# A change to a kernel

A Trainium2 kernel in raw Bass. Each change is traced through the code before it is run; then its result is given, and at the end why.

## The inputs

From the reference program:

~~~python
D_MODEL = 1024
BATCH = 1
SEQ = 512
DEPTH = 1
HG_WIDTH = D_MODEL // 2
HG_HEAD_DIM = 128
HG_HEADS = HG_WIDTH // HG_HEAD_DIM
ML_WIDTH = D_MODEL - HG_WIDTH
ML_V_DIM = 128
ML_HEADS = ML_WIDTH // ML_V_DIM
ML_QK_DIM = ML_V_DIM // 2
D_MIX = HG_WIDTH + ML_WIDTH
CONV_WIDTH = 4
D_FF = 2816
CHUNK = 64
EPS = 1e-6
SPLIT_SIZES = (HG_WIDTH, HG_WIDTH, HG_WIDTH, HG_WIDTH,
               ML_HEADS * ML_QK_DIM, ML_HEADS * ML_QK_DIM,
               ML_WIDTH, ML_WIDTH,
               ML_HEADS, ML_HEADS)
D_IN = 4 * HG_WIDTH + 2 * ML_HEADS * ML_QK_DIM + 2 * ML_WIDTH + 2 * ML_HEADS
PLE_DIM = 256
FFN_RES_WEIGHT = 0.5
NORM_EPS = 1e-6
Q_BLOCK = 128
MLA_HEADS = 8
MLA_NOPE = 64
MLA_ROPE = 32
MLA_QK = MLA_NOPE + MLA_ROPE
MLA_V = 64
Q_LORA = 384
KV_LORA = 256
ROPE_BASE = 10000.0
SB_HEADS = 8
SB_HEAD_DIM = 64
SB_WIDTH = SB_HEADS * SB_HEAD_DIM
MLA_WIDTH = MLA_HEADS * MLA_V
COL_CQ = Q_LORA
COL_CKV = KV_LORA
COL_KROPE = MLA_ROPE
COL_SB = 3 * SB_WIDTH
def setup_inputs(seed=0):
    out = dict(first_inputs(seed))
    for name, value in second_inputs(seed + 1).items():
        if name != "x":
            out[name + "_2"] = value
    return out
def setup_inputs(seed=0):
    import zlib
    import numpy as np
    out = dict(_drawn_inputs(seed))
    spreads = {}
    factors = {'conv_b': 4.801,
     'ffn1_norm_2': 8.0,
     'mix_norm_2': 8.0,
     'q_latent_norm_2': 8.0,
     'kv_latent_norm_2': 8.0,
     'q_head_norm_2': 8.0,
     'k_head_norm_2': 8.0,
     'ffn2_norm_2': 23.198,
     'ple_norm_2': 64.0,
     'p_2': 2.772,
     'w_ple_gate_2': 4.148,
     'w_ple_proj_2': 2.77}
    for name, (base, spread) in spreads.items():
        noise = np.random.default_rng([zlib.crc32(name.encode()), seed]).standard_normal(out[name].shape)
        drawn = base * np.exp(spread * noise) if base else spread * noise
        out[name] = __import__('jax').numpy.asarray(drawn.astype(out[name].dtype))
    for name, factor in factors.items():
        out[name] = (out[name] * factor).astype(out[name].dtype)
    return out
~~~

## The kernel

This version passes the check below. Parts that the changes do not touch are left out, as marked.

~~~python
import numpy as np
import concourse.bass as bass
from concourse import mybir
from concourse.alu_op_type import AluOpType as ALU
F32 = mybir.dt.float32
F32R = mybir.dt.float32r
I32 = mybir.dt.int32
U32 = mybir.dt.uint32
BF16 = mybir.dt.bfloat16
ACT = mybir.ActivationFunctionType
AX = mybir.AxisListType
P = 128
T = 512
NT = T // P
D = 1024
KD = D // P
DFF = 2816
KF = DFF // P
EPS = 1e-6
HEADS = 4
DK = 128
CH = 64
NC = T // CH
ML_QK = 64
CONV = 4
AH = 8
NOPE, ROPE, QK, HV = 64, 32, 96, 64
KCQ, KCKV = 3, 2
HALF = KF // 2
SLOT = 1152
RAW, PAIR = 3, 3
NEVER = -1e30
C_ID, C_ONE, C_LE, C_LT, C_NSUF, C_NONE, C_NGT, C_NGE, C_LEVEL = (i * P for i in range(9))
LEVELS = (1, 2, 4, 8, 16, 32)
C_RESET = C_LEVEL + len(LEVELS) * P
C_SEL = C_RESET + T
C_FREQ = C_SEL + HEADS * P
N_CONST = C_FREQ + ROPE // 2
PARAMS = {}
_n = 0
for _name, _w in (("norm_pre", 3 * KD), ("conv_w", CONV * HEADS), ("conv_b", HEADS),
                  ("lb", 2 * HEADS), ("hgrn_norm", HEADS), ("mlstm_norm", HEADS), ("ffn1_norm", KD),
                  ("mix_norm", KD), ("q_latent", KCQ), ("kv_latent", KCKV), ("ffn2_norm", KD), ("ple_norm", KD)):
    PARAMS[_name] = _n
    _n += _w
N_PARAM = _n
CAUSAL = [(i, i * P, P, i * P) for i in range(NT)] + [(0, P, 3 * P, T), (2, 3 * P, P, T + 3 * P), (1, 2 * P, 2 * P, 2 * T)]
N_CAUSAL = 2 * T + 2 * P
def causal_column(i, j):
    if i == j:
        return i * P
    return next(c + j * P - t0 for (n, t0, w, c) in CAUSAL[NT:] if n == i)
SUMMED = [(T, P, 0, 1), (T + P, 2 * T, P, 2), (T + P, 2 * P, T + P, 2), (T + 2 * P, 3 * P, 0, 2),
          (2 * T, 2 * P, T + P, 2), (2 * T + P, 3 * P, 0, 1)]
ROWS = [(3, 0), (2, T), (0, T + 3 * P), (1, 2 * T)]
GATE_AT = 18
LATENT_AT = KF - 2 * (KCQ + KCKV)
LO_AT = 12
FIRST = [4, 5, 6, 7, 0, 1, 2, 3]
FILL = [8, 9, 10, 11, 16, 17, 18, 19, 28, 20, 21, 22, 23, 12, 13, 14, 15, 24, 25, 26, 27]
MIX_ORDER = FIRST + FILL
CHUNKS = ([("ffn1_in", i) for i in range(2 * KF)] + [("ffn1_out", i) for i in range(KF)]
# ... lines 63 to 69 stand in the diff
NUMBER = {c: n for n, c in enumerate(CHUNKS)}
NORM = {name: n + 1 for n, name in enumerate(("hg", "ml", "ql", "kl"))}
SPREAD = {name: n + 1 for n, name in enumerate(
    [f"hg{h}" for h in range(HEADS)] + [f"ml{h}" for h in range(HEADS)])}
FFN_IN = ("ffn1_in", "ffn2_in", "ffn3_in", "ffn4_in")
FFN_OUT = ("ffn1_out", "ffn2_out", "ffn3_out", "ffn4_out")
CHUNK_BANK = (4, 5, 6, 7)
OUT_BANK = (4, 6, 0, 2)
TURN_BANK = (4, 0)
FEATURES = (0, 2, 1, 3, 4, 6, 5, 7)
TAIL = 3
ML_CAUSAL = [(0, 0, T, 0), (1, P, 3 * P, T), (3, 3 * P, P, T + 3 * P), (2, 2 * P, 2 * P, 2 * T)]
ML_BASE = {i: c for i, _, _, c in ML_CAUSAL}
LAST_OUT = [("ffn1_out", KF - 1), ("mix_out", KD - 1), ("ffn2_out", KF - 1), ("ffn3_out", KF - 1), ("proj_out", KD - 1),
            ("ffn4_out", KF - 1)]
OUT_FACTOR = (0.5, 1.0, 0.5, 0.5, 1.0, 0.5)
LATE = (0, 2, 3, 4, 5, 6)
class Box:
    def __init__(self, nc, a, out):
        self.nc, self.a, self.out = nc, a, out
        at = (nc.sbuf_base + 63) // 64 * 64
        def place(name, cols, dt, offset):
            return nc.alloc_sbuf_tensor_at(name, [P, cols], dt, offset=offset)
        self.const = place("const", N_CONST, F32, at); at += N_CONST * 4 + (-N_CONST * 4) % 64
        self.param = place("param", N_PARAM, F32, at); at += N_PARAM * 4 + (-N_PARAM * 4) % 64
        self.misc = place("misc", 256, F32, at); at += 1024
        self.x = place("x", KD * T, F32, at); at += KD * T * 4
        self.raw, self.hi, self.lo = [], [], []
        for s in range(RAW):
            self.raw.append(place(f"w_raw{s}", SLOT, F32, at)); at += SLOT * 4
        for s in range(PAIR):
            self.hi.append(place(f"w_hi{s}", SLOT, F32R, at)); at += SLOT * 4
            self.lo.append(place(f"w_lo{s}", SLOT, F32R, at)); at += SLOT * 4
        self.split_sums = [place(f"split_sums{s}", N_CAUSAL, F32R, at + (s - PAIR) * 2 * SLOT * 4) for s in range(PAIR)]
        scratch_at = at
        self.sc = [place(f"scratch{i}", T, F32, at + i * T * 4) for i in range(7)]
        at += 7 * T * 4
        self.scf = place("scratch_f32", 7 * T, F32, scratch_at)
        self.junk = place("junk", D, BF16, scratch_at)
        self.post = place("post_gain", D, F32, scratch_at + 5 * T * 4)
        self.sums_lhs = place("sums_lhs", 2 * P, F32R, scratch_at + 6 * T * 4)
        self.diag = place("diag", NT * P, F32, at); at += NT * P * 4
        self.spare = place("spare", T, F32, at); at += T * 4
        self.uhi = place("u_hi", KD * T, F32R, at)
        self.ulo = place("u_lo", KD * T, F32R, at + KD * T * 4)
        self.uf = place("u_f32", 2 * KD * T, F32, at)
        at += 2 * KD * T * 4
        self.hhi = place("hidden_hi", KF * T, F32R, at)
        self.hlo = place("hidden_lo", KF * T, F32R, at + KF * T * 4)
        self.big = place("work", 2 * KF * T, F32, at)
        self.psum = nc.alloc_psum_tensor("psum", [P, 8 * T], F32)
        self.ps = [self.psum[:, b * T:(b + 1) * T] for b in range(8)]
        self.y_ss, self.y_r, self.x_ss, self.x_r = (self.misc[:, NT * n:NT * (n + 1)] for n in range(4))
        self.half = self.misc[:, 16:16 + NT]
        self.eps = self.misc[:, 252:253], self.misc[:, 253:254]
        sem = nc.alloc_semaphore
        self.ident_loaded, self.param_loaded, self.consts_loaded = sem("ident_loaded"), sem("param_loaded"), sem("consts_loaded")
        self.x_loaded = [sem(f"x{t}_loaded") for t in range(NT)]
        self.bias_loaded, self.positions_loaded = sem("bias_loaded"), sem("positions_loaded")
        self.gains_loaded, self.p_loaded, self.stored = sem("gains_loaded"), sem("p_loaded"), sem("stored")
        self.w_landed = [sem(f"w_landed{s}") for s in range(RAW)]
        self.w_split, self.w_used = sem("w_split"), sem("w_used")
        self.post_loaded, self.y_ready, self.y_squared, self.y_root = sem("post_loaded"), sem("y_ready"), sem("y_squared"), sem("y_root")
        self.t_done, self.x_updated, self.x_squared, self.x_root = sem("t_done"), sem("x_updated"), sem("x_squared"), sem("x_root")
        self.eps_set, self.x_inv, self.y_inv = sem("eps_set"), sem("x_inv"), sem("y_inv")
        self.x_diag, self.x_turned, self.u_hi, self.u_lo = sem("x_diag"), sem("x_turned"), sem("u_hi_done"), sem("u_lo_done")
        self.factor_root, self.factor_inv, self.factor_half = sem("factor_root"), sem("factor_inv"), sem("factor_half")
        self.factor_spread, self.factor_copied = sem("factor_spread"), sem("factor_copied")
        self.norm_var, self.norm_root, self.norm_inv = sem("norm_var"), sem("norm_root"), sem("norm_inv")
        self.diag_done, self.spread_done = sem("diag_done"), sem("spread_done")
        self.gate_scaled, self.silu_done, self.multiplied = sem("gate_scaled"), sem("silu_done"), sem("multiplied")
        self.hid_hi, self.hid_lo = sem("hid_hi"), sem("hid_lo")
        self.proj_scaled = sem("proj_scaled")
        self.pair_hi, self.pair_lo, self.last_lo = sem("pair_hi"), sem("pair_lo"), sem("last_lo")
        self.qf_taken, self.filled, self.gates_done = sem("qf_taken"), sem("filled"), sem("gates_done")
        self.lb_step, self.lb_exp, self.k_done, self.logf_done = sem("lb_step"), sem("lb_exp"), sem("k_done"), sem("logf_done")
        self.s_zero, self.g_done, self.ends_done = sem("s_zero"), sem("g_done"), sem("ends_done")
        self.expo_in, self.expo, self.level_mul = sem("expo_in"), sem("expo"), sem("level_mul")
        self.scored, self.kept = sem("scored"), sem("kept")
        self.turned, self.turned_copied = sem("turned"), sem("turned_copied")
# ... lines 150 to 162 left out
        self.up_done, self.head_sq, self.head_summed = sem("up_done"), sem("head_sq"), sem("head_summed")
        self.head_root, self.head_inv, self.head_normed = sem("head_root"), sem("head_inv"), sem("head_normed")
        self.head_rot, self.head_roped = sem("head_rot"), sem("head_roped")
        self.head_turned, self.head_copied, self.v_copied = sem("head_turned"), sem("head_copied"), sem("v_copied")
# ... lines 167 to 184 left out
    def pair(self, name, i):
        n = NUMBER[name, i]
# ... lines 187 to 197 left out
def wait_factors(k, eng, s):
    eng.wait_ge(k.factor_inv, LATE.index(s) + 1)
def wait_stream(k, eng, s, i):
    if s:
        eng.wait_ge(k.x_updated, NT * (s - 1) + i + 1)
    else:
        eng.wait_ge(k.x_loaded[i], 16)
def out_tile(k, i):
    return k.psum[:, OUT_BANK[i] * T:(OUT_BANK[i] + 2) * T]
def wait_out(k, eng, st, i):
    if i < NT - 1:
        eng.wait_ge(k.y_ready, 3 * st + i + 1)
    else:
        eng.wait_ge(k.w_used, NUMBER[LAST_OUT[st]] + 1)
def wait_out_taken(k, eng, st, i):
    eng.wait_ge(k.x_updated, NT * st + i + 1)
# ... lines 214 to 219 left out
def wait_filled(k, eng, tile_number):
    eng.wait_ge(k.filled, FILL.index(tile_number) + 1)
# ... lines 222 to 236 left out
def pool_split(k, n):
# ... lines 238 to 242 left out
    if n >= PAIR:
        pool.wait_ge(k.w_used, n - PAIR + 1)
# ... lines 245 to 260 left out
def gpsimd_program(k):
    pool = k.nc.gpsimd
    spare = NUMBER["branch", 0] + 1
# ... lines 264 to 272 left out
def pe_dense(k, name, i, bank):
# ... lines 274 to 278 left out
    m.then_inc(k.w_used, 1)
def pe_dense_half(k, s, name, i, bank, p):
# ... lines 281 to 289 left out
    if p:
        m.then_inc(k.w_used, 1)
# ... lines 292 to 333 left out
def pe_out(k, st, name, count, xhi, xlo, ready, free, order):
    pe = k.nc.tensor
    for kk in range(count - TAIL):
# ... lines 337 to 344 left out
        m.then_inc(k.w_used, 1)
    tail = list(range(count - TAIL, count))
    steps = [(0, tail[:-1]), (1, tail[:-1]), (0, tail[-1:]), (1, tail[-1:]), (2, tail), (3, tail)]
    for step, (i, part) in enumerate(steps):
        for kk in part:
# ... lines 350 to 355 left out
            if i == NT - 1:
                m.then_inc(k.w_used, 1)
# ... lines 358 to 552 left out
    spreads("hg")
    fill(23)
    pe.wait_ge(k.hd_normed, HEADS)
    wait_filled(k, pe, 23)
    pe_turn(k, g.mv_in, 0, 4 * NT)
    fill(12)
    logits(0)
    fill(13)
    values(0)
    logits(1)
    fill(14)
    values(1)
    pe_head_sums(k, HEADS)
    logits(2)
    fill(15)
    values(2)
    pe_head_sums(k, HEADS + 1)
    logits(3)
    fill(24)
    values(3)
    pe_head_sums(k, HEADS + 2)
    fill(25)
    pe_head_sums(k, HEADS + 3)
    fill(26)
    fill(27)
    spreads("ml")
    def ready(kk):
        pe.wait_ge(k.pair_lo, kk + 1)
    def free(i):
        if i == 0:
            wait_filled(k, pe, FILL[-1])
        elif i == 1:
            pe.wait_ge(k.hd_copied, 2 * HEADS)
            pe.wait_ge(k.norm_var, NORM["ml"])
        else:
            pe.wait_ge(k.hd_normed, HEADS + 2 * i - 2)
    pe_out(k, 1, "mix_out", KD, g.hi, g.lo, ready, free, range(NT))
def pe_head_sums(k, n):
    pe = k.nc.tensor
    pe.wait_ge(k.hd_sq, n + 1)
    c = n % HEADS * NT
    for i in range(NT):
        m = pe.matmul(k.ps[7][:, c + i:c + i + 1], (k.sc[0], k.sc[6])[n % 2][:, i * P:(i + 1) * P], k.cst(C_ONE, 1), start=True, stop=True)
    m.then_inc(k.hd_summed, 1)
LAT_HI = lambda k, t: tile(k.hlo, LATENT_AT + t)
LAT_LO = lambda k, t: tile(k.hlo, LATENT_AT + KCQ + KCKV + t)
ROPE_ROWS = slice(NOPE, QK)
def pe_attention_mixer(k):
    pe = k.nc.tensor
    pe_enter(k, 4, "proj_in")
    for i in range(2, 34):
        if i >= 4:
            pe.wait_ge(k.proj_scaled, i - 3)
        pe_dense(k, "proj_in", i, CHUNK_BANK[i % 4])
        if i == 8:
            pe_latent_sums(k, 0, KCQ, 0)
        elif i == 11:
            pe_turn_key_rope(k)
        elif i == 18:
            pe_latent_sums(k, KCQ, KCKV, 1)
        elif i == 26:
            pe.wait_ge(k.norm_var, NORM["kl"])
            pe.wait_ge(k.kr_step, 1)
            pe_turn(k, k.big[:, 14 * T:18 * T], 0, 4 * NT)
    pe_make_heads(k)
    pe_attend(k)
    pe_merge(k)
def pe_latent_sums(k, first, count, bank):
    pe = k.nc.tensor
    for t in range(count):
        pe.wait_ge(k.lat_sq, first + t + 1)
        pe.matmul(k.ps[bank], k.cst(C_ONE), k.sc[1 + t % 2][:, :], start=t == 0, stop=t == count - 1).then_inc(k.lat_summed, 1)
def pe_turn_key_rope(k):
    pe = k.nc.tensor
    pe.wait_ge(k.proj_scaled, KCQ + KCKV + 1)
    x = tile(k.big, KCQ + KCKV)[ROPE_ROWS, :]
    for i in range(NT):
        m = pe.transpose(k.ps[2][:, i * ROPE:(i + 1) * ROPE], x[:, i * P:(i + 1) * P], k.const[ROPE_ROWS, C_ID + NOPE:C_ID + QK])
    m.then_inc(k.kr_turned, 1)
UNITS = 16
# ... lines 633 to 639 stand in the diff
        self.normed = QK if self.is_q else NOPE
        self.bank = k.ps[u % 4][:, 0:4 * self.width]
        self.heads = self.bank.rearrange("p (h c) -> p h c", c=self.width)
        self.sq = k.sc[u % 2][:, 0:4 * self.normed]
        self.x = k.sc[2 + u % 3][:, 0:4 * QK]
        self.x3 = self.x.rearrange("p (h c) -> p h c", c=QK)
        self.rot = [k.sc[6][:, n * P:(n + 1) * P].rearrange("p (h c) -> p h c", c=ROPE) for n in range(2)]
        self.r = k.misc[:, 32 + 4 * u:36 + 4 * u]
        self.turned = k.ps[4 + u % 4][0:QK, :].rearrange("p (h t) -> p h t", t=P)
        self.turned_bank = k.ps[4 + u % 4]
        at = (0 if self.is_q else KD * T) + self.g * 4 * T
        self.out = k.uf[0:QK, at:at + 4 * T].rearrange("p (h t) -> p h t", t=T)[:, :, self.i * P:(self.i + 1) * P]
# ... lines 652 to 661 stand in the diff
    if U.i == 0:
        pe.wait_ge(k.w_split, 2 * n + 2)
    if u >= 4:
        pe.wait_ge(k.head_normed, u - 3)
    tokens = slice(U.i * P, (U.i + 1) * P)
    for t in range(U.tiles):
        c = slice(t * 4 * U.width, (t + 1) * 4 * U.width)
        xhi, xlo = LAT_HI(k, U.first + t)[:, tokens], LAT_LO(k, U.first + t)[:, tokens]
        pe.matmul(U.bank, xhi, hi[:, c], start=t == 0, stop=False)
        pe.matmul(U.bank, xhi, lo[:, c], start=False, stop=False)
        m = pe.matmul(U.bank, xlo, hi[:, c], start=False, stop=t == U.tiles - 1)
    m.then_inc(k.w_used if U.i == 3 else k.up_done, 1)
def pe_turn_unit(k, u):
    pe, U = k.nc.tensor, Unit(k, u)
    pe.wait_ge(k.head_roped, u + 1)
    if u >= 4:
        pe.wait_ge(k.head_copied, u - 3)
    for j in range(4):
        m = pe.transpose(U.turned_bank[0:QK, j * P:(j + 1) * P], U.x[:, j * QK:(j + 1) * QK], k.cst(C_ID))
    m.then_inc(k.head_turned, 1)
def pe_make_heads(k):
    pe = k.nc.tensor
    pe.wait_ge(k.lat_hi, KCQ + KCKV)
    pe.wait_ge(k.lat_lo, KCQ + KCKV)
    pe.wait_ge(k.proj_scaled, 34)
    pe.wait_ge(k.turned_copied, TURNED + 1)
    for u in range(UNITS):
        pe_up(k, u)
        if u >= LAG:
            pe_turn_unit(k, u - LAG)
    pe_turn_unit(k, UNITS - LAG)
def half(h):
    return slice(h % 2 * HV, (h % 2 + 1) * HV)
class Heads:
    def __init__(self, k):
        row = lambda t, n: t[:, n * N_CAUSAL:(n + 1) * N_CAUSAL]
        self.Q = [tile(k.uf, h) for h in range(AH)]
        self.K = [tile(k.uf, KD + h) for h in range(AH)]
        self.v, self.sv = k.B(0), k.big[:, 14 * T:18 * T]
        self.sq, self.sk = [tile(k.big, 6 + n) for n in range(4)], [tile(k.big, 10 + n) for n in range(4)]
        self.probs, turned, *self.z = (row(k.big[:, (KF + LATENT_AT) * T:], n) for n in range(4))
        self.turned = [[(0, N_CAUSAL, turned)], [(0, 2 * T, k.big[:, 4 * T:6 * T]), (2 * T, N_CAUSAL, k.diag[:, 0:N_CAUSAL - 2 * T])]]
        self.soft = [row(k.scf, n) for n in range(2)]
        free = NUMBER["branch", 0] % PAIR
        self.soft_hi, self.soft_lo = k.split_sums[(free + 1) % PAIR][:, :], k.split_sums[(free + 2) % PAIR][:, :]
        self.mx, self.nb, self.rs = (k.misc[:, c:c + AH * NT] for c in (96, 130, 162))
        masks = k.sc[5][:, :].bitcast(BF16)
        self.id16, self.ngt16, self.nge16 = (masks[:, n * P:(n + 1) * P] for n in range(3))
        self.nsuf, self.none = k.sums_lhs[:, 0:P], k.sums_lhs[:, P:2 * P]
        self.o = self.sk + self.sq
    def turned_at(self, h, c, n):
        return next(x[:, c - a:c - a + n] for a, b, x in self.turned[h % 2] if a <= c and c + n <= b)
COMPLETE = {3: [0], 4: [4], 5: [1, 5], 6: [6], 7: [2], 8: [7, 3]}
PAIRS = [n for h in sorted(COMPLETE) for n in COMPLETE[h]]
CAUSAL_BLOCKS = sorted(CAUSAL, key=lambda x: (x[0], x[1]))
def pe_attend(k):
    pe, H = k.nc.tensor, Heads(k)
    A0, B0 = 0, 3 * T
    def stick_logits(h):
        if h:
            pe.wait_ge(k.probs_done, h)
        else:
            pe.wait_ge(k.masks_done, 5)
            pe.wait_ge(k.head_normed, UNITS - 1)
        for i, t0, n, c in CAUSAL:
            m = pe.matmul(k.psum[:, A0 + c:A0 + c + n], H.sk[h // 2][half(h), i * P:(i + 1) * P], H.sq[h // 2][half(h), t0:t0 + n], start=True, stop=True)
        m.then_inc(k.z_logits, 1)
    def stick_sums(h):
        first = {}
        def add(c, n, lhs, rhs):
            b = c // T
            m = pe.matmul(k.psum[:, B0 + c:B0 + c + n], lhs, rhs, start=b not in first, stop=True, skip_group_check=b in first)
            first[b] = True
            return m
        if h:
            pe.wait_ge(k.p_copied, h)
        else:
            pe.wait_ge(k.head_normed, UNITS)
            pe.wait_ge(k.head_copied, UNITS)
        for part, ready in ((H.soft_hi, k.soft_hi), (H.soft_lo, k.soft_lo)):
            pe.wait_ge(ready, h + 1)
            for c in range(0, N_CAUSAL, T):
                n = min(T, N_CAUSAL - c)
                add(c, n, H.nsuf, part[:, c:c + n])
            for c, first_from, step, blocks in SUMMED:
                if step == 0:
                    rhs = part[:, first_from:first_from + P].unsqueeze(1).broadcast_to([P, blocks, P])
                elif step == P:
                    rhs = part[:, first_from:first_from + blocks * P]
                else:
                    rhs = part.rearrange("p (b t) -> p b t", t=step)[:, :, first_from:first_from + P]
                add(c, blocks * P, H.none, rhs)
        m = add(0, T, H.id16, H.nge16.unsqueeze(1).broadcast_to([P, NT, P]))
        m.then_inc(k.soft_summed, 1)
# ... lines 756 to 762 stand in the diff
            m = pe.matmul(k.psum[:, c + n - P:c + n], H.id16, H.ngt16, start=False, stop=True, skip_group_check=True)
            if i in (ROWS[0][0], ROWS[-1][0]):
                m.then_inc(k.logits_done, 1)
    def transpose(h):
        pe.wait_ge(k.divided, h + 1)
        pe.wait_ge(k.z_added, h + 1)
        for i, c in ROWS:
            for j in range(i + 1):
                to = B0 + causal_column(j, i)
                m = pe.transpose(k.psum[:, to:to + P], H.probs[:, c + j * P:c + (j + 1) * P], k.cst(C_ID))
        m.then_inc(k.p_turned, 1)
    def values(h, m):
        if h is not None:
            pe.wait_ge(k.z_weights, h + 1)
            if h:
                pe.wait_ge(k.z_out, h)
        if m is not None:
            pe.wait_ge(k.p_copied, m + 1)
            if m:
                pe.wait_ge(k.o_out, m)
        last = len(CAUSAL_BLOCKS) - 1
        for n, (i, t0, width, c) in enumerate(CAUSAL_BLOCKS):
            if h is not None:
                v = H.sv[:, ((h // 2) * NT + i) * P + h % 2 * HV:((h // 2) * NT + i) * P + (h % 2 + 1) * HV]
                z = pe.matmul(k.ps[7][half(h), t0:t0 + width], v, H.z[h % 2][:, c:c + width], start=n == 0, stop=n == last, skip_group_check=True)
            if m is not None:
                v = H.v[:, (m * NT + i) * HV:(m * NT + i + 1) * HV]
                o = pe.matmul(k.ps[6][half(m), t0:t0 + width], v, H.turned_at(m, c, width), start=n == 0, stop=n == last, skip_group_check=True)
        if h is not None:
            z.then_inc(k.z_values, 1)
        if m is not None:
            o.then_inc(k.o_values, 1)
    for h in range(AH):
        stick_logits(h)
        if h:
            stick_sums(h - 1)
        else:
            for u in range(UNITS - LAG + 1, UNITS):
                pe_turn_unit(k, u)
        logits(h)
        if h:
            transpose(h - 1)
            values(h - 1, h - 2 if h > 1 else None)
    stick_sums(AH - 1)
    transpose(AH - 1)
    values(AH - 1, AH - 2)
    values(None, AH - 1)
def pe_merge(k):
    pe = k.nc.tensor
    for j in range(KD):
        n, hi, lo = k.pair("branch", j)
        pe.wait_ge(k.w_split, 2 * n + 2)
        b = 2 * (j % 2)
        if j >= 2:
            pe.wait_ge(k.merge_dve, 3 * (j - 2) + 2)
        else:
            pe.wait_ge(k.probs_done, AH)
        for part in (1, 0):
            for t in range(4):
                kk = 4 * part + t
                if j == 0:
                    pe.wait_ge(k.pair_hi, KD + PAIRS.index(kk) + 1)
                    if kk in COMPLETE[AH]:
                        pe.wait_ge(k.last_lo, COMPLETE[AH].index(kk) + 1)
                    else:
                        pe.wait_ge(k.pair_lo, KD + PAIRS.index(kk) + 1)
                m = mm3(pe, k.ps[b + part], hi, lo, slice(kk * P, (kk + 1) * P), tile(k.uhi, kk), tile(k.ulo, kk), t == 0, t == 3)
        m.then_inc(k.w_used, 1)
    def ready(kk):
        pe.wait_ge(k.merge_lo, kk + 1)
    def free(i):
        if i == 0:
            pe.wait_ge(k.p_copied, AH)
        elif i == 1:
            pe.wait_ge(k.z_out, AH)
            pe.wait_ge(k.o_out, AH)
        else:
            pe.wait_ge(k.merge_dve, 3 * (4 + i) + 2)
    pe_out(k, 4, "proj_out", KD, lambda kk: tile(k.hhi, kk), lambda kk: tile(k.hlo, LO_AT + kk), ready, free, (0, 1, 2, 3))
GATE_BANK, PROJ_BANK = (4, 5, 6, 7), (0, 1, 2, 3)
def pe_embed(k):
    pe = k.nc.tensor
    def gate(h, c, tiles):
# ... lines 846 to 861 left out
        if NT - 1 in tiles:
            m.then_inc(k.w_used, 1)
    def proj(h):
# ... lines 865 to 867 left out
        for i in range(NT):
# ... lines 869 to 876 left out
            m.then_inc(k.e_proj if i < NT - 1 else k.w_used, 1)
# ... lines 878 to 1025 left out
def act_gated_mixer(k):
# ... lines 1027 to 1031 left out
    def first(n, function):
        i = FIRST[n]
        act.wait_ge(k.w_used, NUMBER["mix_in", i] + 1)
        act.activation(tile(k.big, i), k.ps[CHUNK_BANK[n % 4]], function).then_inc(k.qf_taken, 1)
    def take(i, function=None):
        act.wait_ge(k.w_used, NUMBER["mix_in", i] + 1)
# ... lines 1038 to 1204 left out
def act_make_heads(k):
# ... lines 1206 to 1208 left out
    def root(u):
        U = Unit(k, u)
        act.wait_ge(k.head_summed, u + 1)
        bias = k.eps[0] if U.is_q else k.misc[:, 26 + U.i:27 + U.i]
        act.activation(U.r, U.r, ACT.Sqrt, bias=bias, scale=1.0 / QK).then_inc(k.head_root, 1)
    def out(u):
        U = Unit(k, u)
# ... lines 1216 to 1218 left out
        act.activation(U.out, U.turned, ACT.Copy, scale=U.gain).then_inc(k.head_copied, 1)
    for u in range(UNITS):
        U = Unit(k, u)
# ... lines 1222 to 1225 left out
        if not U.is_q:
            act.copy(U.v, U.heads[:, :, NOPE:NOPE + HV]).then_inc(k.v_copied, 1)
# ... lines 1228 to 1284 left out
def act_embed(k):
# ... lines 1286 to 1290 left out
    for h in range(2):
        for i in range(NT):
            if i < NT - 1:
                act.wait_ge(k.e_gate, 3 * h + i + 1)
            else:
                act.wait_ge(k.w_used, NUMBER["embed", 5 * h + 3] + 1)
# ... lines 1297 to 1396 left out
def dve_ffn(k, f, s):
# ... lines 1398 to 1400 left out
    for i in range(KF):
        sg, hm = k.sc[1 + i % 2][:, :], k.sc[3 + i % 2][:, :]
        dve.wait_ge(k.w_used, NUMBER[FFN_IN[f], 2 * i] + 1)
# ... lines 1404 to 1406 left out
        dve.wait_ge(k.w_used, NUMBER[FFN_IN[f], 2 * i + 1] + 1)
# ... lines 1408 to 1683 left out
    for of_key in range(2):
        g1, g2 = (k.sc[6][:, of_key * ROPE + c:of_key * ROPE + c + f].unsqueeze(1).broadcast_to([P, NT, f]) for c in (0, f))
        straight, swapped = rope_table(k, of_key, 0), rope_table(k, of_key, 1)
        dve.tensor_tensor(straight[:, :, 0:f], cos, g1, ALU.mult)
        dve.tensor_tensor(straight[:, :, f:ROPE], cos, g2, ALU.mult)
        dve.scalar_tensor_tensor(out=swapped[:, :, 0:f], in0=sin, scalar=-1.0, in1=g2, op0=ALU.mult, op1=ALU.mult)
        d = dve.tensor_tensor(swapped[:, :, f:ROPE], sin, g1, ALU.mult)
    d.then_inc(k.rope_ready, 1)
def dve_attention_mixer(k):
    dve = k.nc.vector
    def latent_norm(name, first, count, bank):
        dve.wait_ge(k.lat_summed, first + count)
        dve_norm(k, name, k.sc[3][:, :], k.ps[bank], count * P)
        dve.wait_ge(k.norm_inv, NORM[name])
    def latent(t, name, n):
        x = tile(k.big, t)
        dve.scalar_tensor_tensor(out=x, in0=x, scalar=k.par(name, n), in1=k.sc[3][:, :], op0=ALU.mult, op1=ALU.mult).then_inc(k.lat_scaled, 1)
        dve.wait_ge(k.lat_hi, t + 1)
        dve.tensor_tensor(LAT_LO(k, t), x, LAT_HI(k, t).bitcast(F32), ALU.subtract).then_inc(k.lat_lo, 1)
    dve.wait_ge(k.factor_copied, LATE.index(4) + 1)
    for i in range(34):
        dve.wait_ge(k.w_used, NUMBER["proj_in", i] + 1)
        dve.scalar_tensor_tensor(out=tile(k.big, i), in0=k.ps[CHUNK_BANK[i % 4]], scalar=HV ** -0.5 if 6 <= i < 10 else 1.0,
                                 in1=k.diag[:, :], op0=ALU.mult, op1=ALU.mult).then_inc(k.proj_scaled, 1)
        if i == 9:
            latent_norm("ql", 0, KCQ, 0)
            latent(0, "q_latent", 0)
        elif i == 10:
            latent(1, "q_latent", 1)
            latent(2, "q_latent", 2)
        elif i == 13:
            dve_key_rope(k)
        elif i == 15:
            dve_masks(k)
        elif i == 19:
            latent_norm("kl", KCQ, KCKV, 1)
            latent(3, "kv_latent", 0)
        elif i == 20:
            latent(4, "kv_latent", 1)
    dve_make_heads(k)
    dve_attend(k)
    dve_merge(k)
    dve_out(k, 4)
def key_rope(k):
    return k.sc[5][:, 256:256 + P], k.sc[4][:, 0:P], k.sc[4][:, P:2 * P]
def dve_key_rope(k):
    dve, f = k.nc.vector, ROPE // 2
    out, x, t = key_rope(k)
    sums, bias = k.misc[:, 22:26], k.misc[:, 26:30]
    x3, t3, out3 = (a.rearrange("p (i f) -> p i f", i=NT) for a in (x, t, out))
    straight, swapped = rope_table(k, 1, 0), rope_table(k, 1, 1)
    dve.wait_ge(k.kr_turned, 1)
    dve.tensor_copy(x, k.ps[2][:, 0:NT * ROPE]).then_inc(k.kr_step, 1)
    dve.wait_ge(k.rope_ready, 1)
    dve.wait_ge(k.kr_step, 1)
    dve.tensor_tensor(t3[:, :, 0:f], x3[:, :, f:ROPE], swapped[:, :, 0:f], ALU.mult)
    dve.tensor_tensor(t3[:, :, f:ROPE], x3[:, :, 0:f], swapped[:, :, f:ROPE], ALU.mult)
    dve.tensor_tensor(out3, x3, straight, ALU.mult).then_inc(k.kr_step, 1)
    dve.wait_ge(k.kr_step, 2)
    dve.tensor_tensor(out, out, t, ALU.add)
    dve.tensor_tensor(x, x, x, ALU.mult).then_inc(k.kr_step, 1)
    dve.wait_ge(k.kr_step, 3)
    dve.tensor_reduce(sums, x3, AX.X, ALU.add).then_inc(k.kr_step, 1)
    dve.wait_ge(k.kr_step, 4)
    dve.tensor_scalar(bias, sums, 1.0 / QK, EPS, ALU.mult, ALU.add).then_inc(k.kr_step, 1)
def dve_masks(k):
    dve, H = k.nc.vector, Heads(k)
    for to, c in ((H.id16, C_ID), (H.ngt16, C_NGT), (H.nge16, C_NGE)):
        dve.tensor_copy(to, k.cst(c)).then_inc(k.masks_done, 1)
def dve_make_heads(k):
    dve, H, f = k.nc.vector, Heads(k), ROPE // 2
    def sums(u):
        U = Unit(k, u)
        dve.wait_ge(k.head_sq, u + 1)
        dve.tensor_reduce(U.r, U.sq.rearrange("p (h c) -> p h c", c=U.normed), AX.X, ALU.add).then_inc(k.head_summed, 1)
    def norm(u):
        U = Unit(k, u)
        dve.wait_ge(k.head_root, u + 1)
        dve.reciprocal(U.r, U.r).then_inc(k.head_inv, 1)
        dve.wait_ge(k.head_inv, u + 1)
# ... lines 1764 to 1770 stand in the diff
        if U.is_q:
            straight, swapped = (rope_table(k, 0, n)[:, U.i, :].unsqueeze(1).broadcast_to([P, 4, ROPE]) for n in range(2))
            a, b = U.rot
            dve.wait_ge(k.head_normed, u + 1)
            if u:
                dve.wait_ge(k.head_roped, u)
# ... lines 1777 to 1783 stand in the diff
            dve.tensor_tensor(x3[:, :, NOPE:QK], kr, r3.broadcast_to([P, 4, ROPE]), ALU.mult).then_inc(k.head_roped, 1)
    for u in range(UNITS):
        sums(u)
        if u:
            norm(u - 1)
    norm(UNITS - 1)
    for to, c in ((H.nsuf, C_NSUF), (H.none, C_NONE)):
        dve.tensor_copy(to, k.cst(c)).then_inc(k.masks_done, 1)
def dve_attend(k):
    dve, H = k.nc.vector, Heads(k)
    B0 = 3 * T
    def add_sums(h):
        zh = H.z[h % 2]
        dve.wait_ge(k.soft_summed, h + 1)
        dve.tensor_tensor(zh, zh, k.psum[:, B0:B0 + N_CAUSAL], ALU.add).then_inc(k.z_added, 1)
    def maxima(h):
        dve.wait_ge(k.logits_done, 2 * h + 1)
        for n, (i, c) in enumerate(ROWS):
            if n == 1:
                dve.wait_ge(k.logits_done, 2 * h + 2)
            x = h * NT + i
            d = dve.tensor_reduce(H.mx[:, x:x + 1], k.psum[:, c:c + (i + 1) * P], AX.X, ALU.max)
        d.then_inc(k.row_max, 1)
        dve.wait_ge(k.row_max, h + 1)
        hs = slice(h * NT, (h + 1) * NT)
        dve.tensor_scalar(H.nb[:, hs], H.mx[:, hs], -QK ** -0.5, None, ALU.mult).then_inc(k.neg_max, 1)
    def turned(h):
        dve.wait_ge(k.p_turned, h + 1)
        if h >= 2:
            dve.wait_ge(k.o_values, h - 1)
        for a, b, x in H.turned[h % 2]:
            d = dve.tensor_copy(x[:, 0:b - a], k.psum[:, B0 + a:B0 + b])
        d.then_inc(k.p_copied, 1)
    def stick_out(h):
        dve.wait_ge(k.z_values, h + 1)
        dve.tensor_copy(H.o[4 + h // 2][half(h), :], k.ps[7][half(h), :]).then_inc(k.z_out, 1)
    def mla_out(h):
        dve.wait_ge(k.o_values, h + 1)
        dve.tensor_copy(H.o[h // 2][half(h), :], k.ps[6][half(h), :]).then_inc(k.o_out, 1)
    def softplus(h):
        s, zh = H.soft[h % 2], H.z[h % 2]
        dve.wait_ge(k.z_act, 3 * h + 3)
        dve.scalar_tensor_tensor(out=s, in0=zh, scalar=0.0, in1=s, op0=ALU.max, op1=ALU.add).then_inc(k.soft_dve, 1)
        dve.wait_ge(k.soft_dve, 2 * h + 1)
        dve_mask(k, s, C_LT).then_inc(k.soft_dve, 1)
    def split(h):
        dve.wait_ge(k.soft_hi, h + 1)
        dve.tensor_tensor(H.soft_lo, H.soft[h % 2], H.soft_hi.bitcast(F32), ALU.subtract).then_inc(k.soft_lo, 1)
    def divide(h):
        hs = slice(h * NT, (h + 1) * NT)
        dve.wait_ge(k.probs_done, h + 1)
        dve.reciprocal(H.rs[:, hs], H.rs[:, hs]).then_inc(k.rs_inv, 1)
    def last_pairs():
        for n in COMPLETE[AH]:
            dve.wait_ge(k.pair_hi, KD + PAIRS.index(n) + 1)
            dve.tensor_tensor(tile(k.ulo, n), H.o[n], tile(k.uhi, n).bitcast(F32), ALU.subtract).then_inc(k.last_lo, 1)
    for h in range(AH):
        if h:
            add_sums(h - 1)
        maxima(h)
        softplus(h)
        if h:
            turned(h - 1)
        split(h)
        divide(h)
        if h:
            stick_out(h - 1)
            if h > 1:
                mla_out(h - 2)
    add_sums(AH - 1)
    turned(AH - 1)
    stick_out(AH - 1)
    mla_out(AH - 2)
    mla_out(AH - 1)
    last_pairs()
def dve_merge(k):
    dve = k.nc.vector
    dve.wait_ge(k.gate_sig, 16)
    for j in range(KD):
        x, y, b = k.sc[j % 2][:, :], k.sc[2 + j % 2][:, :], 2 * (j % 2)
        dve.wait_ge(k.w_used, NUMBER["branch", j] + 1)
# ... lines 1865 to 1871 left out
def dve_embed(k):
# ... lines 1873 to 1878 left out
    for h in range(2):
        for i in range(NT):
# ... lines 1881 to 1884 left out
            else:
                dve.wait_ge(k.w_used, NUMBER["embed", 5 * h + 4] + 1)
# ... lines 1887 to 1926 left out
def proj_in(w):
# ... lines 1928 to 1956 left out
def layout(i):
# ... lines 1958 to 1966 left out
    return {
# ... lines 1968 to 1976 left out
        "proj_in": proj_in(f["w_in_2"][0]),
        "q_up": head_rows(f["w_q_up_2"][0], QK), "kv_up": head_rows(f["w_kv_up_2"][0], NOPE + HV),
# ... lines 1979 to 1998 left out
~~~

## The check

Each version is built for the chip and then run in the instruction-level simulator with its race detector on. The run must end, and the outputs must be finite and agree with the reference within bounds. A version can fail by a data race, a semaphore race, a deadlock, NaN or inf, wrong values, a read of memory that it has not written, or a refusal by the build. The simulator fills memory that was never written with NaN and refuses most reads of bytes that still belong to an earlier tile.

## Change 1, to the kernel above

~~~diff
--- before.py
+++ after.py
@@ -63,7 +63,7 @@
           + [("mix_in", i) for i in MIX_ORDER] + [("mix_out", i) for i in range(KD)]
           + [("ffn2_in", i) for i in range(2 * KF)] + [("ffn2_out", i) for i in range(KF)]
           + [("ffn3_in", i) for i in range(2 * KF)] + [("ffn3_out", i) for i in range(KF)]
-          + [("proj_in", i) for i in range(34)] + [("q_up", i) for i in range(2)] + [("kv_up", i) for i in range(2)]
+          + [("proj_in", i) for i in range(34)] + [(name, i) for i in range(2) for name in ("q_up", "kv_up")]
           + [("branch", i) for i in range(KD)] + [("proj_out", i) for i in range(KD)]
           + [("ffn4_in", i) for i in range(2 * KF)] + [("ffn4_out", i) for i in range(KF)]
           + [("embed", i) for i in range(10)])
@@ -633,7 +633,7 @@
 LAG = 3
 class Unit:
     def __init__(self, k, u):
-        self.is_q, self.g, self.i = u < 8, u // 4 % 2, u % 4
+        self.is_q, self.g, self.i = u % 2 == 0, u // 8, u % 8 // 2
         self.name = "q_up" if self.is_q else "kv_up"
         self.tiles, self.first = (KCQ, 0) if self.is_q else (KCKV, KCQ)
         self.width = QK if self.is_q else NOPE + HV
@@ -652,10 +652,10 @@
         self.gain = k.misc[0:QK, 128:129] if self.is_q else k.misc[0:QK, 129:130]
         self.v = k.B(0).rearrange("p (m i c) -> p m i c", i=NT, c=HV)[:, 4 * self.g:4 * self.g + 4, self.i, :]
 def wait_up(k, eng, u):
-    if u % 4 == 3:
-        eng.wait_ge(k.w_used, NUMBER[Unit(k, u).name, u // 4 % 2] + 1)
+    if u % 8 >= 6:
+        eng.wait_ge(k.w_used, NUMBER[Unit(k, u).name, u // 8] + 1)
     else:
-        eng.wait_ge(k.up_done, u // 4 * 3 + u % 4 + 1)
+        eng.wait_ge(k.up_done, u // 8 * 6 + u % 8 + 1)
 def pe_up(k, u):
     pe, U = k.nc.tensor, Unit(k, u)
     n, hi, lo = k.pair(U.name, U.g)
@@ -756,7 +756,7 @@
     def logits(h):
         pe.wait_ge(k.z_copied, h + 1)
         if h % 4 == 0:
-            pe.wait_ge(k.head_copied, 12 + h)
+            pe.wait_ge(k.head_copied, 8 + 2 * h)
         for i, c in ROWS:
             n = (i + 1) * P
             pe.matmul(k.psum[:, c:c + n], H.Q[h][0:QK, i * P:(i + 1) * P], H.K[h][0:QK, 0:n], start=True, stop=True)
@@ -1764,7 +1764,7 @@
         if u >= 3:
             dve.wait_ge(k.head_turned, u - 2)
         if not U.is_q:
-            dve.wait_ge(k.v_copied, u - 7)
+            dve.wait_ge(k.v_copied, u // 2 + 1)
         r3 = U.r.unsqueeze(2)
         x3 = U.x3
         dve.tensor_tensor(x3[:, :, 0:U.normed], U.heads[:, :, 0:U.normed], r3.broadcast_to([P, 4, U.normed]), ALU.mult).then_inc(k.head_normed, 1)
@@ -1777,7 +1777,7 @@
             dve.tensor_tensor(b[:, :, 0:f], x3[:, :, NOPE + f:QK], swapped[:, :, 0:f], ALU.mult)
             dve.tensor_tensor(b[:, :, f:ROPE], x3[:, :, NOPE:NOPE + f], swapped[:, :, f:ROPE], ALU.mult)
             dve.tensor_tensor(a, x3[:, :, NOPE:QK], straight, ALU.mult).then_inc(k.head_rot, 1)
-            dve.wait_ge(k.head_rot, u + 1)
+            dve.wait_ge(k.head_rot, u // 2 + 1)
             dve.tensor_tensor(x3[:, :, NOPE:QK], a, b, ALU.add).then_inc(k.head_roped, 1)
         else:
             kr = key_rope(k)[0][:, U.i * ROPE:(U.i + 1) * ROPE].unsqueeze(1).broadcast_to([P, 4, ROPE])
~~~

### Trace

1. The hunks, in the diff's order.
 - `CHUNKS`: the four head-weight chunks go from q0, q1, kv0, kv1 to q0, kv0, q1, kv1. This touches the raw and pair slots, `w_split` and `w_used`.
 - `Unit`: even u is q and odd u is kv, with g = u // 8 and i = u % 8 // 2. This touches the PSUM banks, `sc`, `U.out` and `U.v`.
 - `wait_up`: new counts on `w_used` and `up_done`.
 - `logits`: `head_copied` 12 + h becomes 8 + 2h.
 - `norm`: `v_copied` u - 7 becomes u // 2 + 1.
 - `norm`: `head_rot` u + 1 becomes u // 2 + 1.

2. Chunk order. Let N be the number of branch 0; then q0 = N-4, kv0 = N-3, q1 = N-2, kv1 = N-1. `m.then_inc(k.w_used if U.i == 3 else k.up_done, 1)` fires on `w_used` where i = 3: units 6 (q0), 7 (kv0), 14 (q1), 15 (kv1). That is the chunk order, so `w_used` counts the same chunks that NUMBER names.

3. Do three pair slots suffice now that two chunks are live together? The split of chunk n waits for `w_used` >= n - 2.
 - kv0 needs N-5, and q1 needs N-4, meaning every proj_in chunk is used. Both hold before unit 0.
 - kv1 needs N-3, so q0 must be used, which unit 6 does. Unit 9 is its first reader.
 - Branch 0 needs kv0 used, at unit 7.

 No unit waits for a chunk whose slot a later unit frees, so no cycle appears here. The `w_split` wait sits under `if U.i == 0`, which is units 0, 1, 8 and 9: once per chunk, before its first matmul.

4. Do `soft_hi` and `soft_lo` overwrite weights in use? They take slots free+1 and free+2, now q1 and kv1. Their data come after `z_logits`, whose matmul follows every `pe_up` on the tensor queue. The Trainium skill's TensorE page says matmuls complete in program order, so units 14 and 15 have read their weights by then. `spare = NUMBER["branch", 0] + 1` still names the next claimant of those slots; the lines around it are left out.

5. `wait_up` counts. Units 0 to 5 raise `up_done` to 6 and units 8 to 13 to 12. The formula `u // 8 * 6 + u % 8 + 1` gives 1 for u = 0, 6 for u = 5, 7 for u = 8 and 12 for u = 13. Units 6, 7, 14 and 15 take the `w_used` branch with their own name and u // 8. All sixteen match.

6. Do PSUM banks collide? `U.bank` is `ps[u % 4]`, reused under `head_normed` >= u - 3. Unit 4 waits for 1 and unit 15 for 12, the norm of unit 11. A kv bank is also read by the ScalarE copy to `U.v`, and `dve.wait_ge(k.v_copied, u // 2 + 1)` precedes the norm. Unit 1 asks 1, unit 7 asks 4, unit 15 asks 8, exactly that unit's own copy. So the bank is released only after this copy and the norm, and the two never overlap. The copy follows the unit's own `wait_up` and waits for nothing from that norm on a printed line.

7. `head_rot`. Only q units increment it: u = 0 gives 1, u = 6 gives 4, u = 14 gives 8, and u // 2 + 1 agrees. The old u + 1 would never be met from u = 2 on; the hunk replaces it. Before `b` is rewritten, `head_roped` >= u covers the add of unit u - 2, since the kv unit between increments later on the same queue.

8. Is `rot` in `sc[6]` still being read when `nsuf` and `none` go to `sums_lhs`, the same bytes? The last q unit used to be 7 and is now 14. Its add reads `a, b`; then norm(15) issues its reciprocal and waits `head_inv` >= 16. That reciprocal follows the add on the in-order VectorE queue, so the wait covers the add before the copies are issued.

9. `x` rotates over `sc[2]` to `sc[4]`. Unit 3 waits for `head_turned` >= 1 and unit 15 for 13, so the former owner is transposed out. The key rope result is in columns 256 to 383 of `sc[5]`; the bf16 masks fill columns 0 to 191. Interleaving writes neither.

10. Earlier writes: K outputs and v now begin at unit 1, not 8.
 - K lands in the `u_lo` half of `uf`, an operand of proj_in. The copy reads `U.turned`, which the tensor queue fills after all proj_in matmuls. The waits inside `out` are left out, but they served unit 0's identical write to `u_hi`.
 - v goes to `k.B(0)`, whose definition is left out. It spans four tiles. If it is work tiles 0 to 3, they hold latents, read before `pe.wait_ge(k.lat_hi, KCQ + KCKV)` and `pe.wait_ge(k.lat_lo, KCQ + KCKV)` pass. Live tiles 6 to 33 hold the queries, keys, values and gates, and 34 to 43 the split latents.

 Could v overwrite a rope table that q units still need? `rope_table` is left out too. If those are the four tiles, proj_in trips 0 to 3 write them before the key rope at i = 13 reads its table, so no table can lie there.

11. The kv roots need `misc` columns 26 to 29 from unit 1 on. VectorE writes them in `dve_key_rope` at proj_in trip 13, long before `sums(1)`. ScalarE's `root` waits for `head_summed` >= u + 1, an increment later on that VectorE queue.

12. `logits`. h = 0 asks for `head_copied` 8: units 0 to 7 hold all four tokens of Q and K for heads 0 to 3. h = 4 asks for 16, all units. Heads 1 to 3 and 5 to 7 use the same groups. 12 + h at h = 0 would only have been stronger.

13. Entry to attention. `stick_logits(0)` writes banks 0 to 2 after `head_normed` >= 15, covering units 12, 13 and 14; unit 13's v copy comes before its norm. Bank 3 and the turned banks 4 to 7 are written after `head_normed` and `head_copied` reach 16. `soft` over `sc[0]` to `sc[4]` depends on left-out ScalarE lines, but which `sc` tile units 14 and 15 occupy is unchanged, since it goes by u alone.

14. Weighing. Every count keyed to unit kind was altered consistently, and the rest go by u. No fault appears on a printed line. The riskiest new access is the overwrite of `sc[6]` after unit 14's rotation, closed by `dve.wait_ge(k.head_inv, u + 1)` at u = 15. What remains is a left-out ScalarE line tied to a fixed unit number. The forecast is a pass.

Verdict before the run: it passes the check (chance of passing: 89 in 100).

### Result

The version passed the check. It also gave the right result on a Trainium2 chip.

## Why change 1 passed

A near version deadlocked:

~~~text
DeadlockException: Deadlock detected!
simulate(): machine quiescent with 46 timeline(s) still parked — deadlock:
  core 0 I-10844: parked on SemWait { wait: SyncWait { sync_type: semaphore, id: 208, ant_name: Some("head_roped"), wait_mode: sem_ge_imm, wait_value: Some(3), wait_reg: None }, receive_overhead_ns: 29 }
  core 0 I-108
~~~

From that version to this one:

~~~diff
--- before.py
+++ after.py
@@ -1778,5 +1778,5 @@
             dve.tensor_tensor(b[:, :, f:ROPE], x3[:, :, NOPE:NOPE + f], swapped[:, :, f:ROPE], ALU.mult)
             dve.tensor_tensor(a, x3[:, :, NOPE:QK], straight, ALU.mult).then_inc(k.head_rot, 1)
-            dve.wait_ge(k.head_rot, u + 1)
+            dve.wait_ge(k.head_rot, u // 2 + 1)
             dve.tensor_tensor(x3[:, :, NOPE:QK], a, b, ALU.add).then_inc(k.head_roped, 1)
         else:
~~~

The easiest break was `head_rot`. The rule comes from the code: only the `if U.is_q` branch increments it, and with `u % 2 == 0` the q units are 0, 2, …, 14, so unit u raises it to u // 2 + 1. `dve.wait_ge(k.head_rot, u // 2 + 1)` therefore asks 1 at unit 0, 2 at unit 2 and 8 at unit 14, each exactly reached by that unit's own increment.

The near version differs in that line alone and asks `u + 1`. Unit 0 passes with 1. Unit 2 asks 3 while the count stands at 2, and the next increment lies behind the wait on the same queue. Units 0 and 1 have raised `head_roped` to 2, so it never reaches 3. The message shows a wait on `head_roped` for 3; this is likely `pe.wait_ge(k.head_roped, u + 1)` in `pe_turn_unit` at u = 2, though the message names only an instruction id and the lines of other engines are partly left out. The VectorE wait on `head_rot` for 3 is not in the printed part of the message.

In the kernel before the change, `u + 1` was protected by the order `u < 8`: units 0 to 7 were all q, so unit u was the increment number u + 1.

The trace in hindsight. Step 7 decided it: "Only q units increment it", with 1, 4 and 8 at units 0, 6 and 14, and the old count failing from u = 2, as the near version's run shows. Step 10 rests on the left-out `k.B(0)` and `rope_table` and argues by condition; steps 4, 10 and 13 meet left-out lines for the spare slot, the waits inside `out` and the ScalarE side of `soft`. The passing run settles these doubts for the simulator, and the chip gave the right result as well. Step 8 closes the `sc[6]` overwrite through `head_inv` reaching 16 after unit 14's add, which holds on the printed lines.

To carry over. When two kinds of work unit are interleaved in one loop, recount each wait whose semaphore only one kind increments, as `head_rot` here, because a formula in the loop index that fitted the grouped order can ask for a count that is never reached.
